# A change to a kernel

A Trainium2 kernel in raw Bass. Each change is traced through the code before it is run; then its result is given, and at the end why.

## The inputs

From the reference program:

~~~python
D_MODEL = 2048
BATCH = 1
SEQ = 256
DEPTH = 1
N_META = 16
CHUNK = 64
HG_CHUNK = 16
LEAD_PAD = CHUNK - N_META
EPS = 1e-6
NEG = -1e30
LB_FLOOR = 1e-30
HG_HEADS = 4
HG_KDIM = 128
HG_VDIM = 128
HG_KEY = HG_HEADS * HG_KDIM
HG_WIDTH = HG_HEADS * HG_VDIM
ML_HEADS = 4
ML_QK = 64
ML_V = 128
ML_QK_W = ML_HEADS * ML_QK
ML_WIDTH = ML_HEADS * ML_V
GATE_CAP = 15.0
SSM_HEADS = 16
SSM_HEADDIM = 64
SSM_WIDTH = SSM_HEADS * SSM_HEADDIM
SSM_STATE = 128
SSM_GROUPS = 4
SSM_BC = SSM_GROUPS * SSM_STATE
CONV_W = 4
CONV_CH = SSM_WIDTH + 2 * SSM_BC
D_MIX = HG_WIDTH + ML_WIDTH + SSM_WIDTH
IN_SPLITS = (HG_KEY, HG_KEY, HG_WIDTH, HG_WIDTH,
             ML_QK_W, ML_QK_W, ML_WIDTH, ML_WIDTH, ML_HEADS, ML_HEADS,
             SSM_WIDTH, CONV_CH, SSM_HEADS)
D_IN = sum(IN_SPLITS)
N_GROUPS_MOE = 4
EXPERTS_PER_GROUP = 8
N_EXPERTS = N_GROUPS_MOE * EXPERTS_PER_GROUP
TOP_K = 2
D_EXPERT = 512
MOE_BLOCK = 128
kernel_name = 'hymba_hgrn2_mlstm_ssd_hmoe'
~~~

The reference program's inputs, by name, type and shape:

~~~text
x: float32 [1, 256, 2048]
meta_tokens: float32 [16, 2048]
hg_lb_logits: float32 [1, 512]
norm_mix_w: float32 [1, 2048]
w_in: float32 [1, 2048, 6680]
hg_norm_w: float32 [1, 512]
ml_b_i: float32 [1, 4]
ml_b_f: float32 [1, 4]
ml_norm_w: float32 [1, 512]
ssm_conv_w: float32 [1, 4, 2048]
ssm_conv_b: float32 [1, 2048]
ssm_dt_bias: float32 [1, 16]
ssm_a_log: float32 [1, 16]
ssm_d: float32 [1, 16]
ssm_norm_w: float32 [1, 1024]
w_out: float32 [1, 2048, 2048]
norm_ffn_w: float32 [1, 2048]
moe_w_group: float32 [1, 2048, 4]
moe_b_group: float32 [1, 4]
moe_w_router: float32 [1, 4, 2048, 8]
moe_b_router: float32 [1, 4, 8]
moe_w1: float32 [1, 32, 2048, 512]
moe_w3: float32 [1, 32, 2048, 512]
moe_w2: float32 [1, 32, 512, 2048]
final_norm_w: float32 [2048]
~~~

## The kernel

This version passes the check below. Parts that the changes do not touch are left out, as marked.

~~~python
import numpy as np
import concourse.bass as bass
from concourse import mybir
from contextlib import ExitStack
class Steps:
    def __init__(self, eng, sem):
        self.eng, self.sem, self.n, self.reg, self.per = eng, sem, 0, None, 0
    def link(self, ins):
        ins.then_inc(self.sem, 1)
        self.n += 1
        self.eng.wait_ge(self.sem, self.n if self.reg is None else self.reg * self.per + self.n)
    def enter(self, reg, per):
        self.reg, self.per, self.before = reg, per, self.n
    def leave(self, passes):
        assert self.n - self.before == self.per, (self.n - self.before, self.per)
        self.n = self.before + self.per * passes
        self.reg = None
def hymba_moe_layer(nc, x, meta_tokens, hg_lb_logits, norm_mix_w, w_in, hg_norm_w, ml_b_i, ml_b_f,
                    ml_norm_w, ssm_conv_w, ssm_conv_b, ssm_dt_bias, ssm_a_log, ssm_d, ssm_norm_w,
                    w_out, norm_ffn_w, moe_w_group, moe_b_group, moe_w_router, moe_b_router,
                    moe_w1, moe_w3, moe_w2, final_norm_w, out):
    f32 = mybir.dt.float32
    i32 = mybir.dt.int32
    u32 = mybir.dt.uint32
    ALU = mybir.AluOpType
    ACT = mybir.ActivationFunctionType
    AX = mybir.AxisListType
    P = 128
    D = x.shape[2]
    NM = meta_tokens.shape[0]
    SEQ = x.shape[1]
    T = NM + SEQ
    KD = D // P
    TT = [(t, min(P, T - t)) for t in range(0, T, P)]
    NT = len(TT)
    TL = TT[-1][1]
    EPS = 1e-6
    HGH, MLH, SSH, SSG = 4, ml_b_i.shape[1], ssm_d.shape[1], 4
    MLQ = 64
    CONVW = ssm_conv_w.shape[1]
    GRP, EPG = moe_w_router.shape[1], moe_w_router.shape[3]
    NE = GRP * EPG
    FE = moe_w1.shape[3]
    KF = FE // P
    CAP = 64
    NB = -(-T // CAP)
    NOV = (2 * T) // (CAP + 1)
    NC_ = NB * NE
    C_IF = 3584
    C_Z = C_IF + 2 * MLH
    C_DT = C_Z + 3072
    CH = 256
    NG = 2 * MLH + SSH
    NFD = MLH + SSH
    Z0, X0, B0, C0 = 0, 8, 16, 20
    HQ, HF, HV, HG_, MQ, MK, MV, MO = 24, 28, 32, 36, 40, 42, 44, 48
    NP_ = 52
    MIXED = [HG_ + i for i in range(4)] + [MO + i for i in range(4)] + [Z0 + i for i in range(8)]
    PM, PF, PH_, PL, PS, PW, PB = 0, 16, 32, 36, 40, 48, 112
    SLOT = 4096
    NSLOT = 6
    WS0, WS1, WD = 272, 144, TL
    PW_ = WS0 + WS1 + WD
    ctx = ExitStack()
    with ctx:
        def sb(name, shape, dt=f32):
            return ctx.enter_context(nc.sbuf_tensor(name, shape, dt))
        def sem(name):
            return ctx.enter_context(nc.semaphore(name))
        ring = sb("ring", [P, NSLOT * SLOT])
        hT = sb("hT", [P, KD, T])
        uT = sb("uT", [P, KD, T])
        proj = sb("proj", [P, NP_, T])
        pflat = proj[:, :, :].rearrange("p a t -> p (a t)")
        def slot(j):
            return ring[:, j * SLOT:(j + 1) * SLOT]
        def wchunk(j):
            return slot(j).rearrange("p (k c) -> p k c", k=KD)
        xin = ring[:, 4 * SLOT:4 * SLOT + NT * D].rearrange("p (a d) -> p a d", a=NT)
        at = [2 * SLOT]
        def scr(n):
            at[0] += n
            assert at[0] <= NSLOT * SLOT
            return ring[:, at[0] - n:at[0]]
# ... lines 85 to 90 left out
        CB = CBr.rearrange("p (g c) -> p g c", g=4)
# ... lines 92 to 98 left out
        W = [Wb[:, i * 4 * T:(i + 1) * 4 * T].rearrange("p (h t) -> p h t", h=4) for i in range(2)]
# ... lines 100 to 102 left out
        ident = sb("ident", [P, P])
        ones = sb("ones", [P, T])
        before = sb("before", [P, P])
        mcaus = sb("mcaus", [P, PW_])
        LV = [1, 2, 4, 8, 16, 32, 64]
        mlev = sb("mlev", [P, len(LV), P])
        par_rows = CBr[:, 0:P]
        lb_rows = CBr[:, P:2 * P]
# ... lines 111 to 113 left out
        par = sb("par", [P, P + 4])
        lb4 = sb("lb4", [P, 4, 4])
        wg = sb("wg", [P, KD, NG])
        wr = sb("wr", [P, KD, 36])
# ... lines 118 to 120 left out
        gcols = sb("gcols", [NFD, 4])
        ss3 = sb("ss3", [P, NT])
        rs3 = sb("rs3", [P, NT])
        dg = EPb[:, 0:NT * P].rearrange("p (a c) -> p a c", a=NT)
        Rb = sb("Rb", [P, T])
# ... lines 126 to 132 left out
        pb = [ctx.enter_context(nc.psum_tensor(f"bank{i}", [P, 512], f32)) for i in range(8)]
        moff = [0]
        def mo(n):
            moff[0] += n
            assert moff[0] <= NP_ * T
            return pflat[:, moff[0] - n:moff[0]]
# ... lines 139 to 152 left out
        def ro(n):
            rat[0] += n
            assert rat[0] <= NP_ * T
            return pflat[:, rat[0] - n:rat[0]]
# ... lines 157 to 166 left out
        u2d = nc.dram_tensor("tokens_normed", (2 * T, 1024), f32, kind="Internal").ap()
        yd = nc.dram_tensor("expert_rows", (4 * T, 1024), f32, kind="Internal").ap()
        LH = LV + [P, 2 * P]
        NLEV = len(LH)
        LWID = [T if h <= 8 or h == 2 * P else 2 * P for h in LH]
        PAR_DMAS = 11
        HEADS_AT = [[e for e in range(SSH) if 3 + e * 12 // SSH == u] for u in range(16)]
        LEVELS_AT = [[-1, 0], [1, 2], [3, 4], [5, 6], [7, 8]]
        s = {n: sem(n) for n in (
            "lg_T rs2 iotas gmax pairs ranks gmax_e rhs_used rhs_ready idx_ready ov_ready x_in "
            "gatew_in in_a in_b in_ev h_ps y_ps y_out f_done out_sem pool_steps consts pool_waited "
            "xT_ps col_x xs_in col_y y_act y_dve ys_out y_free u2_out act_steps conv_done par_in "
            "routerw_in params_zeroed gate_cols_in rms_ready lb_diff lb_exp alog_exp x_T x_ev "
            "gi_ready gcols_ready li_ready fd_x fd_tanh fd_e em_t em_exp in_tile conv_acc xv_T "
            "xv_ev e_ready e_exp sq_ready sum_ready rs_ready ssm_gated hsig hg_gate hlin hln hv_T "
            "hv_ev lv_d lv_e ml_e ml_exp ml_o ml_abs ml_h mo_gate hg_done sq_acc sq2 u2T_ready "
            "sum2 t_ps t_ev h2_ps h2_ev fw_in xT_ev h_ev hT_ps silu_ev f_sum f_rs dve_steps "
            "diag_ready par_T par_ev R_ready uT_ready gf_ready g_rows g_col g_colev cb_ready cb_ev "
            "bc_ready y_ready pt_ready y_ev lv_ps lv_w lvd_ps lv_ev ho_ps ho_ev ml_ps ml_pt "
            "norm_done lg_ready lg_ev xT_ev2 hT_ready"
        ).split()}
        yt_in = [sem(f"token_rows_in{tb}") for tb in range(2)]
        m_in = [sem(f"expert_in{j}") for j in range(NSLOT)]
        m_free = {j: sem(f"expert_free{j}") for j in (0, 1, 2, 4)}
        LG = GRP + NE
# ... lines 192 to 196 left out
        L = ro(NT * LG).rearrange("p (a c) -> p a c", a=NT)
# ... lines 198 to 204 left out
        OH = ro(NT * 2 * NE).rearrange("p (a j e) -> p a j e", a=NT, j=2)
# ... lines 206 to 214 left out
        F_ = ro(NC_ - NE)
        O_ = ro(NC_ - NE)
        S_ = ro(NC_ - NE)
        Sj = ro(NC_ - NE)
        ovf = ro(4 * NOV).rearrange("p (a c) -> p a c", a=4)
        def routing(dve, V, step):
            def bc(ap, shape):
                return ap.to_broadcast(shape)
# ... lines 223 to 251 left out
            V.tensor_tensor(rt_ex[:, :, GRP:GRP + 1], me_[:, :, 1:2], me_[:, :, 0:1], ALU.subtract).then_inc(s["gmax"], 1)
# ... lines 253 to 259 left out
            V.tensor_tensor(chosen, OH[:, :, 0, :], OH[:, :, 1, :], ALU.add).then_inc(s["pairs"], 1)
# ... lines 261 to 303 left out
            V.tensor_copy(idx_x[:, :], idxf[:, 0, :])
            V.tensor_copy(idx_y[:, :], idxf[:, 1, :]).then_inc(s["idx_ready"], 1)
        AHEAD = 4
        def further_passes(V, step, part):
# ... lines 308 to 320 left out
            if part == AHEAD - 1:
                V.tensor_copy(ov_x[:, :], ovf[:, 0, :])
                V.tensor_copy(ov_y[:, :], ovf[:, 1, :])
                V.tensor_copy(ov_w[:, :], ovf[:, 2, :])
                V.tensor_copy(ov_e[:, :], ovf[:, 3, :]).then_inc(s["ov_ready"], 1)
        nc_block = ctx.enter_context(nc.Block())
        block = nc_block
        SC = [(0, 0, 0, T), (WS0, 1, P, T - P), (WS0 + WS1, 2, 2 * P, TL)]
        def columns(w, c):
            return w[0, :, bass.ds(c, CH)].rearrange("(k p) c -> p k c", p=P)
        @block.sync
        def _(sp):
            sp.dma_start(xin[0:NM, 0, :], meta_tokens[:, :]).then_inc(s["x_in"], 16)
            sp.dma_start(xin[NM:P, 0, :], x[0, 0:P - NM, :]).then_inc(s["x_in"], 16)
            sp.dma_start(xin[:, 1, :], x[0, P - NM:2 * P - NM, :]).then_inc(s["x_in"], 16)
            sp.dma_start(xin[0:TL, 2, :], x[0, 2 * P - NM:SEQ, :]).then_inc(s["x_in"], 16)
            sp.dma_start(wg[:, :, 0:2 * MLH],
                         w_in[0, :, C_IF:C_Z].rearrange("(k p) c -> p k c", p=P)).then_inc(s["gatew_in"], 16)
            sp.dma_start(wg[:, :, 2 * MLH:NG],
                         w_in[0, :, C_DT:C_DT + SSH].rearrange("(k p) c -> p k c", p=P)).then_inc(s["gatew_in"], 16)
            for w, first, passes, base in ((w_in, C_Z, 6, 0), (w_in, 0, 7, 6), (w_out, 0, 4, 13)):
                with sp.Fori(0, passes) as i:
                    for a, landed in enumerate((s["in_a"], s["in_b"])):
                        sp.wait_ge(s["in_ev"], i * 4 + (4 * base + 2 * a + 2))
                        sp.dma_start(wchunk(a), columns(w, i * (2 * CH) + (first + a * CH))).then_inc(landed, 16)
            def expert_weights(n, e):
                for j in range(NSLOT):
                    if j == 4:
                        sp.wait_ge(s["in_ev"], 4 * 17 + 4)
                    sp.wait_ge({3: s["h_ps"], 5: s["y_ps"]}[j] if j in (3, 5) else m_free[j], n + 1)
                    if j < 4:
                        w = (moe_w1, moe_w3)[j % 2]
                        src = w[0, bass.ds(e, 1), (j // 2) * 1024:(j // 2 + 1) * 1024, :].rearrange(
                            "e (k p) f -> p (e k) f", p=P)
                        dst = slot((j + 2) % 6).rearrange("p (k f) -> p k f", f=FE)
                    else:
                        src = moe_w2[0, bass.ds(e, 1), (j - 4) * 256:(j - 3) * 256, :].rearrange(
                            "e (k p) d -> p (e k) d", p=P)
                        dst = slot(j - 4).rearrange("p (k d) -> p k d", d=D)
                    sp.dma_start(dst, src).then_inc(m_in[j], 16)
            with sp.Fori(0, NE) as i:
                expert_weights(i, i)
            sp.wait_ge(s["ov_ready"], 1)
            count = sp.value_load(ov_n[0:1, 0:1], min_val=0, max_val=NOV)
            with sp.If(count > 0):
                with sp.Fori(0, count) as i:
                    e = sp.value_load(ov_e[0:1, bass.ds(i, 1)], min_val=0, max_val=NE - 1)
                    expert_weights(i + NE, e)
            for tb in range(2):
                if tb == 0:
                    sp.wait_ge(s["y_out"], 1)
                sp.dma_start(slot(tb).rearrange("p (j d) -> p j d", j=2),
                             yd[(NM + tb * P) * 4:(NM + (tb + 1) * P) * 4, :].rearrange(
                                 "(t j h) d -> t j (h d)", j=2, h=2)).then_inc(yt_in[tb], 16)
            for tb in range(2):
                sp.wait_ge(s["f_done"], tb + 1)
                sp.dma_start(out[0, tb * P:(tb + 1) * P, :], slot(tb)[:, 0:D]).then_inc(s["out_sem"], 16)
            sp.wait_ge(s["out_sem"], 32)
        @block.gpsimd
        def _(pool):
            V = nc.gpsimd
            step = Steps(pool, s["pool_steps"])
            V.memset(ones[:, :], 1.0)
            V.memset(ident[:, :], 0.0)
            V.memset(mcaus[:, :], 1.0)
            V.memset(mlev[:, :, :], 0.0)
            V.memset(before[:, :], 1.0)
            step.link(V.memset(sel[0:NFD, :, :], 0.0))
            V.affine_select(out=ident[:, :], in_=ident[:, :], compare_op=ALU.not_equal, fill=1.0, base=0,
                            pattern=[[-1, P]], channel_multiplier=1)
            V.affine_select(out=before[:, :], in_=before[:, :], compare_op=ALU.is_gt, fill=0.0, base=0,
                            pattern=[[1, P]], channel_multiplier=-1)
            for c, n in ((0, P), (WS0, P), (WS0 + WS1, TL)):
# ... lines 394 to 397 left out
            for li, h in enumerate(LV):
# ... lines 399 to 402 left out
                last = V.affine_select(out=m, in_=m, compare_op=ALU.is_ge, fill=0.0, base=h - 1,
                                       pattern=[[2 * h, P // (2 * h)], [0, h]], channel_multiplier=-1)
            last.then_inc(s["consts"], 1)
            pool.wait_ge(s["in_ev"], 4 * 17 + 4)
            V.iota(io_e, pattern=[[1, NE]], base=0, channel_multiplier=0, allow_small_or_imprecise_dtypes=True)
            V.iota(io_s, pattern=[[0, 2], [1, CAP]], base=0, channel_multiplier=0,
# ... lines 409 to 414 left out
            step.link(V.memset(half[64:P, :], 1.0))
            V.memset(xs, 0.0).then_inc(s["iotas"], 1)
            last_half, last_row = pool.to_reg(2 * T - 1), pool.to_reg(4 * T - 1)
            def waited():
                pool.sem_inc(s["pool_waited"], 1)
            def gather(m, col, freed=None):
                if freed is not None:
                    pool.wait_ge(s["xT_ps"], freed)
                    waited()
                V.tensor_copy(xcol[:, :], col).then_inc(s["col_x"], 1)
                pool.wait_ge(s["col_x"], m + 1)
                waited()
                V.indirect_dma_start(out=xs, out_offset=None, in_=u2d[:, :],
                                     in_offset=bass.IndirectOffsetOnAxis(ap=xcol[:, 0:1], axis=0),
                                     bounds_check=last_half, oob_is_err=False).then_inc(s["xs_in"], 16)
            def scatter(n, col):
                V.tensor_copy(ycol[:, :], col).then_inc(s["col_y"], 1)
                pool.wait_ge(s["col_y"], n + 1)
                pool.wait_ge(s["y_act"], n + 1)
                pool.wait_ge(s["y_dve"], n + 1)
                waited()
                V.indirect_dma_start(out=yd[:, :],
                                     out_offset=bass.IndirectOffsetOnAxis(ap=ycol[:, 0:1], axis=0),
                                     in_=ysb, in_offset=None,
                                     bounds_check=last_row, oob_is_err=False).then_inc(s["ys_out"], 16)
                pool.wait_ge(s["ys_out"], n * 16 + 16)
                pool.sem_inc(s["y_free"], 1)
            pool.wait_ge(s["u2_out"], NT * 16)
            pool.wait_ge(s["idx_ready"], 1)
            pool.sem_inc(s["y_free"], 1)
            gather(0, idx_x[:, 0:1])
            with pool.Fori(0, NE) as i:
                gather(i + 1, idx_x[:, bass.ds(i + 1, 1)], i + 1)
                scatter(i, idx_y[:, bass.ds(i, 1)])
            pool.wait_ge(s["xs_in"], NE * 16 + 16)
            pool.wait_ge(s["ov_ready"], 1)
            count = pool.value_load(ov_n[0:1, 0:1], min_val=0, max_val=NOV)
            with pool.If(count > 0):
                with pool.Fori(0, count) as i:
                    gather(i + (NE + 1), ov_x[:, bass.ds(i, 1)], i + NE)
                    scatter(i + NE, ov_y[:, bass.ds(i, 1)])
            V.memset(xcol[:, :], 0).then_inc(s["y_out"], 1)
        @block.scalar
        def _(act):
            V = nc.scalar
            step = Steps(act, s["act_steps"])
            act.sem_inc(s["in_ev"], 4)
            act.sem_inc(s["conv_done"], 4)
# ... lines 463 to 473 left out
            for dst, src in par_dmas:
                act.dma_start(dst, src).then_inc(s["par_in"], 16)
            assert len(par_dmas) == PAR_DMAS
            act.dma_start(wr[:, :, 0:GRP], moe_w_group[0].rearrange("(k p) g -> p k g", p=P)).then_inc(s["routerw_in"], 16)
            for g in range(GRP):
                act.dma_start(wr[:, :, GRP + g * EPG:GRP + (g + 1) * EPG],
                              moe_w_router[0, g].rearrange("(k p) e -> p k e", p=P)).then_inc(s["routerw_in"], 16)
            act.wait_ge(s["params_zeroed"], 1)
            for dst, src in ((gcols[0:MLH, 0:1], ml_b_f), (gcols[MLH:NFD, 0:1], ssm_dt_bias),
                             (gcols[MLH:NFD, 1:2], ssm_a_log), (gcols[0:MLH, 2:3], ml_b_i)):
                act.dma_start(dst, src[0].rearrange("(r c) -> r c", c=1)).then_inc(s["gate_cols_in"], 16)
            act.wait_ge(s["x_in"], 64)
            junk = uT[:, 0:8, :].rearrange("p k t -> p (k t)")[:, 0:D]
            for a, (_, n) in enumerate(TT):
                if a:
                    act.wait_ge(s["act_steps"], step.n)
                step.link(V.activation(junk[0:n, :], xin[0:n, a, :], ACT.Square, accum_out=ss3[0:n, a:a + 1]))
            step.link(V.activation(rs3[:, :], ss3[:, :], ACT.Ln, scale=1.0 / D, bias=epsc[:, 0:1]))
            V.activation(rs3[:, :], rs3[:, :], ACT.Exp, scale=-0.5).then_inc(s["rms_ready"], 1)
            act.wait_ge(s["lb_diff"], 1)
            V.activation(lb4[:, 1, :], lb4[:, 0, :], ACT.Exp).then_inc(s["lb_exp"], 1)
            act.wait_ge(s["gate_cols_in"], 64)
            V.activation(gcols[:, 1:2], gcols[:, 1:2], ACT.Exp).then_inc(s["alog_exp"], 1)
            for k in range(KD):
                act.wait_ge(s["x_T"], k + 1)
                V.activation(hT[:, k, :], pb[k % 4][:, 0:T], ACT.Copy).then_inc(s["x_ev"], 1)
            act.wait_ge(s["gi_ready"], 1)
            act.wait_ge(s["gcols_ready"], 1)
            V.activation(gL[:, :], pb[4][0:MLH, 0:T], ACT.Tanh, scale=1.0 / 15, bias=gcols[0:MLH, 2:3]).then_inc(
                s["li_ready"], 1)
            act.wait_ge(s["fd_x"], 1)
# ... lines 505 to 509 left out
            V.activation(gZ[0:MLH, :], gZ[0:MLH, :], ACT.Exp, scale=-1.0).then_inc(s["em_exp"], 1)
            def tiles_out(i, base, func):
                for b in range(4):
                    act.wait_ge(s["in_tile"], i * 4 + (4 * base + b + 1))
                    V.activation(proj[:, bass.ds(i * 4 + (4 * base + b), 1), :].rearrange("p a t -> p (a t)"),
                                 pb[b][:, 0:T], func).then_inc(s["in_ev"], 1)
            def conv_out(i, b):
                act.wait_ge(s["conv_acc"], i * 4 + (b + 1))
                V.activation(proj[:, bass.ds(i * 4 + (X0 + b), 1), :].rearrange("p a t -> p (a t)"),
                             conv[b], ACT.Silu).then_inc(s["conv_done"], 1)
            with act.Fori(0, 2) as i:
                tiles_out(i, 0, ACT.Silu)
            tiles_out(0, 2, ACT.Copy)
            with act.Fori(0, 3) as i:
                tiles_out(i, 3, ACT.Copy)
                for b in range(4):
                    conv_out(i, b)
            def tile_out(g, func=ACT.Copy):
                act.wait_ge(s["in_tile"], g + 1)
                V.activation(proj[:, g, :], pb[g % 4][:, 0:T], func).then_inc(s["in_ev"], 1)
# ... lines 530 to 544 left out
            def squares(made, count, src, sq, groups, tiles):
                act.wait_ge(made, count)
                V.activation(sq[:, 0:groups * tiles, :], src, ACT.Square).then_inc(s["sq_ready"], 1)
            def inverse_rms(groups, tiles):
                for g in range(groups):
                    act.wait_ge(s["sum_ready"], 4 * norm_no[0] + g + 1)
                    last = V.activation(rs4[:, g, :], pb[4 + g][:, 0:T], ACT.Ln, scale=1.0 / (P * tiles),
                                        bias=epsc[:, 0:1])
                step.link(last)
                V.activation(rs4[:, :, :], rs4[:, :, :], ACT.Exp, scale=-0.5).then_inc(s["rs_ready"], 1)
                norm_no[0] += 1
# ... lines 556 to 566 left out
            def v_out(c):
                a, n = c % 3, TT[c % 3][1]
                act.wait_ge(s["hv_T"], c + 1)
                V.activation((hv, mv)[c // 3][0:n, a, :], pb[7][0:n, :], ACT.Copy).then_inc(s["hv_ev"], 1)
# ... lines 571 to 626 left out
            def expert(n, wcol):
                act.wait_ge(s["xT_ps"], n + 1)
                V.activation(xsT[:, 0:4, :, :].rearrange("p c h s -> p (c h s)"), pb[0][:, :],
                             ACT.Copy).then_inc(s["xT_ev"], 1)
                act.wait_ge(s["h_ps"], n + 2)
                V.activation(hs, pb[2][:, :], ACT.Copy).then_inc(s["h_ev"], 1)
                act.wait_ge(s["hT_ps"], n + 1)
                V.activation(ssb, hid_ps[:, :, 0:CAP], ACT.Silu).then_inc(s["silu_ev"], 1)
                act.wait_ge(s["y_ps"], n + 2)
                act.wait_ge(s["y_free"], n + 1)
                V.activation(ysb[:, 0:512], pb[4][:, :], ACT.Copy, scale=wcol).then_inc(s["y_act"], 1)
            with act.Fori(0, NE) as i:
                expert(i, idx_base[:, 2, bass.ds(i, 1)])
            act.wait_ge(s["ov_ready"], 1)
            count = act.value_load(ov_n[0:1, 0:1], min_val=0, max_val=NOV)
            with act.If(count > 0):
                with act.Fori(0, count) as i:
                    expert(i + NE, ov_w[:, bass.ds(i, 1)])
            for tb in range(2):
                act.wait_ge(s["f_sum"], tb + 1)
                step.link(V.activation(slot(tb)[:, D:2 * D], h2[:, tb, :], ACT.Square,
                                       accum_out=fss[:, tb:tb + 1]))
                step.link(V.activation(frs[:, tb:tb + 1], fss[:, tb:tb + 1], ACT.Ln, scale=1.0 / D,
                                       bias=epsc[:, 0:1]))
                V.activation(frs[:, tb:tb + 1], frs[:, tb:tb + 1], ACT.Exp, scale=-0.5).then_inc(s["f_rs"], 1)
        @block.vector
        def _(dve):
            V = nc.vector
            step = Steps(dve, s["dve_steps"])
            V.memset(epsc[:, :], EPS)
            V.memset(ss3[:, :], 1.0)
            V.memset(gcols[:, :], 0.0).then_inc(s["params_zeroed"], 1)
            dve.wait_ge(s["consts"], 1)
            dve.wait_ge(s["rms_ready"], 1)
            for a, (_, n) in enumerate(TT):
                last = V.tensor_scalar(dg[0:n, a, 0:n], ident[0:n, 0:n], rs3[0:n, a:a + 1], None, ALU.mult)
            last.then_inc(s["diag_ready"], 1)
            dve.wait_ge(s["par_T"], 1)
            V.tensor_copy(par[:, :], pb[7][:, 0:P + 4]).then_inc(s["par_ev"], 1)
            dve.wait_ge(s["par_ev"], 1)
            V.tensor_tensor(lb4[:, 0, :], par[:, P:P + 4], par[:, P:P + 4], ALU.subtract).then_inc(s["lb_diff"], 1)
            dve.wait_ge(s["lb_exp"], 1)
            step.link(V.reciprocal(lb4[:, 2, :], lb4[:, 1, :]))
            step.link(V.tensor_tensor(lb4[:, 0, :], lb4[:, 1, :], lb4[:, 2, :], ALU.mult))
# ... lines 671 to 675 left out
            step.link(V.tensor_copy(dcol[64:P, :], dB[64:P, :].rearrange("p (c r) -> p c r", r=2)[:, :, 1]))
            dve.wait_ge(s["alog_exp"], 1)
            V.tensor_scalar(gcols[:, 1:2], gcols[:, 1:2], -1.0, None, ALU.mult)
            V.tensor_scalar(gcols[:, 2:3], gcols[:, 2:3], 1.0 / 15, None, ALU.mult).then_inc(s["gcols_ready"], 1)
            dve.wait_ge(s["R_ready"], 1)
            step.link(V.tensor_copy(Rb[:, :], pb[6][:, 0:T]))
            for k in range(KD):
                dve.wait_ge(s["x_ev"], k + 1)
                V.scalar_tensor_tensor(uT[:, k, :], hT[:, k, :], par[:, PM + k:PM + k + 1], Rb[:, :],
                                       ALU.mult, ALU.mult).then_inc(s["uT_ready"], 1)
            dve.wait_ge(s["gf_ready"], 1)
            dve.wait_ge(s["gcols_ready"], 1)
            V.tensor_scalar(gX[:, :], pb[5][0:NFD, 0:T], gcols[:, 0:1], None, ALU.add).then_inc(s["fd_x"], 1)
            dve.wait_ge(s["fd_tanh"], 1)
            V.tensor_scalar(gX[0:MLH, :], gX[0:MLH, :], -15.0, None, ALU.mult).then_inc(s["fd_x"], 1)
# ... lines 691 to 707 left out
            dve.wait_ge(s["em_exp"], 1)
            V.tensor_scalar(gZ[0:MLH, :], gZ[0:MLH, :], 1e37, None, ALU.min).then_inc(s["g_rows"], 1)
            dve.wait_ge(s["g_col"], 1)
            for a, (_, n) in enumerate(TT):
                last = V.tensor_copy(colc[0:n, a, :], pb[6][0:n, 64 * a:64 * a + 2 * NFD + MLH])
# ... lines 713 to 720 left out
                    def tap(j):
                        return par[:, bass.ds(i * 4 + (PW + 16 * j + b), 1)]
# ... lines 723 to 740 left out
            def ssm_decay(e):
                dve.wait_ge(s["bc_ready"], e + 1)
                for c, a, t, n in SC:
                    r = TT[a][1]
                    last = V.tensor_scalar(E2[0:r, e % 2, c:c + n], pb[4 + e % 2][0:r, t:t + n],
                                           colc[0:r, a, MLH + e:MLH + e + 1], 0.0, ALU.subtract, ALU.min)
                last.then_inc(s["e_ready"], 1)
            def ssm_scores(e):
                dve.wait_ge(s["e_exp"], e + 1)
                if e >= 2:
                    dve.wait_ge(s["y_ready"], e - 1)
                for c, a, t, n in SC:
                    r = TT[a][1]
                    last = V.scalar_tensor_tensor(P2[0:r, e % 2, c:c + n], E2[0:r, e % 2, c:c + n],
                                                  colc[0:r, a, NFD + MLH + e:NFD + MLH + e + 1],
                                                  CB[0:r, e // 4, c:c + n], ALU.mult, ALU.mult)
                last.then_inc(s["pt_ready"], 1)
            def ssm_out(c):
                dve.wait_ge(s["y_ready"], 2 * c + 2)
                V.scalar_tensor_tensor(proj[:, X0 + c, :], proj[:, X0 + c, :], dcol[:, c:c + 1],
                                       pb[6 + c % 2][:, 0:T], ALU.mult, ALU.add).then_inc(s["y_ev"], 1)
                dve.wait_ge(s["y_ev"], c + 1)
                return V.tensor_tensor(proj[:, Z0 + c, :], proj[:, Z0 + c, :], proj[:, X0 + c, :], ALU.mult)
# ... lines 764 to 772 left out
            def group_norm(src, dst, gate, groups, tiles, pcol):
                dve.wait_ge(s["rs_ready"], norm_no[0] + 1)
                for c in range(groups * tiles):
                    last = V.scalar_tensor_tensor(dst(c), src(c), par[:, pcol + c:pcol + c + 1],
                                                  rs4[:, c // tiles, :], ALU.mult, ALU.mult)
                if gate is not None:
                    step.link(last)
                    for c in range(groups * tiles):
                        last = V.tensor_tensor(gate(c), gate(c), dst(c), ALU.mult)
                norm_no[0] += 1
                return last
# ... lines 784 to 798 left out
            def halves(t, l):
                h = LH[l]
                if l == NLEV - 1:
                    return t[:, :, 0:2 * P], t[:, :, 2 * P:T]
                if h <= 8:
                    v = t.rearrange("p a (b r h) -> p (a b) r h", r=2, h=h)
                    return v[:, :, 0, :], v[:, :, 1, :]
                v = t[:, :, 0:2 * P].rearrange("p a (b r h) -> p a b r h", r=2, h=h)
                return v[:, :, :, 0, :], v[:, :, :, 1, :]
            def level_diff(l):
                if l >= 2:
                    dve.wait_ge(s["lv_ps"], l - 1)
                h = LH[l]
                cl, cr = halves(cumT, l)
                wl, wr_ = halves(W[l % 2], l)
                ref = cl[:, :, h - 1:h] if len(cl.shape) == 3 else cl[:, :, :, h - 1:h]
                V.tensor_tensor(wl, ref.to_broadcast(list(cl.shape)), cl, ALU.subtract)
                V.tensor_tensor(wr_, cr, ref.to_broadcast(list(cr.shape)), ALU.subtract).then_inc(s["lv_d"], 1)
            def level_scale(l):
                dve.wait_ge(s["lv_e"], l + 1)
                wl, wr_ = halves(W[l % 2], l)
                kl, _ = halves(proj[:, HF:HF + 4, :], l)
                _, qr = halves(proj[:, HQ:HQ + 4, :], l)
                V.tensor_tensor(wl, wl, kl, ALU.mult)
                V.tensor_tensor(wr_, wr_, qr, ALU.mult).then_inc(s["lv_w"], 1)
# ... lines 824 to 895 left out
                    V.tensor_tensor(v, v, pb[b][:, 0:T], ALU.add).then_inc(s["in_ev"], 1)
# ... lines 897 to 903 left out
            def expert(n, wcol):
                dve.wait_ge(s["xT_ps"], n + 1)
                V.tensor_copy(xsT[:, 4:8, :, :].rearrange("p c h s -> p (c h s)"), pb[1][:, :]).then_inc(
                    s["xT_ev2"], 1)
                dve.wait_ge(s["silu_ev"], n + 1)
                V.tensor_tensor(hTb, ssb, hid_ps[:, :, CAP:2 * CAP], ALU.mult).then_inc(s["hT_ready"], 1)
                dve.wait_ge(s["y_ps"], n + 2)
                dve.wait_ge(s["y_free"], n + 1)
                V.tensor_scalar(ysb[:, 512:1024], pb[5][:, :], wcol, None, ALU.mult).then_inc(s["y_dve"], 1)
# ... lines 913 to 915 left out
            with dve.Fori(AHEAD, NE) as i:
                expert(i, idx_base[:, 2, bass.ds(i, 1)])
            dve.wait_ge(s["ov_ready"], 1)
            count = dve.value_load(ov_n[0:1, 0:1], min_val=0, max_val=NOV)
            with dve.If(count > 0):
                with dve.Fori(0, count) as i:
                    expert(i + NE, ov_w[:, bass.ds(i, 1)])
            dve.wait_ge(s["h2_ev"], 8)
            for tb in range(2):
                dve.wait_ge(yt_in[tb], 16)
                y = slot(tb).rearrange("p (j d) -> p j d", j=2)
                step.link(V.tensor_tensor(h2[:, tb, :], h2[:, tb, :], y[:, 0, :], ALU.add))
                V.tensor_tensor(h2[:, tb, :], h2[:, tb, :], y[:, 1, :], ALU.add).then_inc(s["f_sum"], 1)
            dve.wait_ge(s["fw_in"], 16)
            for tb in range(2):
                dve.wait_ge(s["f_rs"], tb + 1)
                V.scalar_tensor_tensor(slot(tb)[:, 0:D], h2[:, tb, :], frs[:, tb:tb + 1], fw,
                                       ALU.mult, ALU.mult).then_inc(s["f_done"], 1)
        @block.tensor
        def _(pe):
            V = nc.tensor
            def product(outs, pairs, start=True, stop=True):
                n = len(pairs)
                for j, (a, b) in enumerate(pairs):
                    last = V.matmul(outs, a, b, start=start and j == 0, stop=stop and j == n - 1)
                return last
            pe.wait_ge(s["consts"], 1)
            pe.wait_ge(s["par_in"], PAR_DMAS * 16)
            V.transpose(pb[7][:, 0:P], par_rows[:, :], ident[:, :])
            V.transpose(pb[7][:, P:P + 4], lb_rows[0:4, :], ident[0:4, 0:4]).then_inc(s["par_T"], 1)
            pe.wait_ge(s["x_in"], 64)
            pe.wait_ge(s["diag_ready"], 1)
            for a, (t, n) in enumerate(TT):
                last = V.matmul(pb[6][:, t:t + n], ones[0:n, 0:P], dg[0:n, a, 0:n], start=True, stop=True)
            last.then_inc(s["R_ready"], 1)
            for k in range(KD):
                if k >= 4:
                    pe.wait_ge(s["x_ev"], k - 3)
                for a, (t, n) in enumerate(TT):
                    last = V.transpose(pb[k % 4][:, t:t + n], xin[0:n, a, k * P:(k + 1) * P], ident[0:n, 0:n])
                last.then_inc(s["x_T"], 1)
            pe.wait_ge(s["uT_ready"], KD)
            pe.wait_ge(s["gatew_in"], 32)
            product(pb[4][0:MLH, 0:T], [(wg[:, k, 0:MLH], uT[:, k, :]) for k in range(KD)]).then_inc(s["gi_ready"], 1)
            product(pb[5][0:NFD, 0:T], [(wg[:, k, MLH:NG], uT[:, k, :]) for k in range(KD)]).then_inc(s["gf_ready"], 1)
            def project(passes, base, rhs):
                with pe.Fori(0, passes) as i:
                    for a, landed in enumerate((s["in_a"], s["in_b"])):
                        pe.wait_ge(landed, i * 16 + (base + 1) * 16)
                        for b in range(2):
                            pe.wait_ge(s["in_ev"], i * 4 + (4 * base + 2 * a + b + 1))
                            product(pb[2 * a + b][:, 0:T],
                                    [(wchunk(a)[:, k, b * P:(b + 1) * P], rhs(k)) for k in range(KD)]).then_inc(
                                        s["in_tile"], 1)
            def uT_k(k):
                return uT[:, k, :]
            def tile(g):
                if g % 2 == 0:
                    pe.wait_ge((s["in_a"], s["in_b"])[g // 2 % 2], 16 * (g // 4 + 1))
                pe.wait_ge(s["in_ev"], g + 1)
                product(pb[g % 4][:, 0:T], [(wchunk(g // 2 % 2)[:, k, g % 2 * P:(g % 2 + 1) * P], uT[:, k, :])
                                            for k in range(KD)]).then_inc(s["in_tile"], 1)
            project(2, 0, uT_k)
            pe.wait_ge(s["g_rows"], 1)
            for a, (t, n) in enumerate(TT):
                V.transpose(pb[6][0:n, 64 * a:64 * a + NFD], gX[:, t:t + n], ident[0:NFD, 0:NFD])
                V.transpose(pb[6][0:n, 64 * a + NFD:64 * a + 2 * NFD], gA[:, t:t + n], ident[0:NFD, 0:NFD])
                last = V.transpose(pb[6][0:n, 64 * a + 2 * NFD:64 * a + 2 * NFD + MLH], gL[:, t:t + n],
                                   ident[0:MLH, 0:MLH])
            last.then_inc(s["g_col"], 1)
            project(4, 2, uT_k)
            def by_token(dst_bank, tile0, tiles, a):
                t, n = TT[a]
                for j in range(tiles):
                    last = V.transpose(dst_bank[0:n, j * P:(j + 1) * P], proj[:, tile0 + j, t:t + n], ident[:, :])
                return last
            def row(bank, r, rows, src):
                return V.matmul(bank[:, 0:T], sel[0:rows, r, :], src[0:rows, :], start=True, stop=True)
            def causal(out_, v, scores):
                for j, (c, a, t, n) in enumerate(SC):
                    r = TT[a][1]
                    last = V.matmul(out_[:, t:t + n], v(a, r), scores(r, c, n), start=j == 0, stop=j == NT - 1)
                return last
# ... lines 999 to 1006 left out
            def ssm_row(e):
                if e >= 2:
                    pe.wait_ge(s["e_ready"], e - 1)
                row(pb[4 + e % 2], MLH + e, NFD, gX).then_inc(s["bc_ready"], 1)
# ... lines 1011 to 1036 left out
            def norm_sums(sq, groups, tiles, banks):
                pe.wait_ge(s["sq_ready"], norm_no[0] + 1)
                for g in range(groups):
                    product(pb[banks + g][:, 0:T],
                            [(ones[:, 0:P], sq[:, g * tiles + j, :]) for j in range(tiles)]).then_inc(s["sum_ready"], 1)
                norm_no[0] += 1
# ... lines 1043 to 1046 left out
            def v_by_token(c):
                if c:
                    pe.wait_ge(s["hv_ev"], c)
                by_token(pb[7], (HV, MV)[c // 3], 4, c % 3).then_inc(s["hv_T"], 1)
# ... lines 1051 to 1118 left out
            pe.sem_inc(s["h_ps"], 1)
            pe.sem_inc(s["y_ps"], 1)
# ... lines 1121 to 1207 left out
_INS = ['x', 'meta_tokens', 'hg_lb_logits', 'norm_mix_w', 'w_in', 'hg_norm_w', 'ml_b_i', 'ml_b_f', 'ml_norm_w',
        'ssm_conv_w', 'ssm_conv_b', 'ssm_dt_bias', 'ssm_a_log', 'ssm_d', 'ssm_norm_w', 'w_out', 'norm_ffn_w',
        'moe_w_group', 'moe_b_group', 'moe_w_router', 'moe_b_router', 'moe_w1', 'moe_w3', 'moe_w2', 'final_norm_w']
_OUTS = [((1, 256, 2048), 'float32')]
def kernel(**inputs):
# ... lines 1213 to 1218 left out
    for name in _INS:
        a = _np.ascontiguousarray(inputs[name])
        arrays[f"in_{name}_dram"] = a
        args.append(nc.dram_tensor(f"in_{name}_dram", a.shape, _mybir.dt.from_np(a.dtype), kind="ExternalInput").ap())
    for i, (shape, dtype) in enumerate(_OUTS):
        dt = _mybir.dt.from_np(_np.dtype(dtype))
        args.append(nc.dram_tensor(f"out_{i}_dram", shape, dt, kind="ExternalOutput").ap())
# ... lines 1226 to 1229 left out
~~~

## The check

Each version is built for the chip and then run in the instruction-level simulator with its race detector on. The run must end, and the outputs must be finite and agree with the reference within bounds. A version can fail by a data race, a semaphore race, a deadlock, NaN or inf, wrong values, a read of memory that it has not written, or a refusal by the build. The simulator fills memory that was never written with NaN and refuses most reads of bytes that still belong to an earlier tile. The race detector takes semaphore waits and drains, with what follows from them, as order. Queue order serves between TensorE's matmuls and transposes, except in the row-tile case below; on another engine it does not order a compute instruction's write after an earlier compute instruction's read, whatever the distance. It also counts as data races, when nothing orders them, two engines on one PSUM bank and 32-partition quadrant, reads included; two matmuls from different row tiles of one tiling mode into one bank and quadrant; and two Pool instructions in which different Q7 cores both read or both write the same 16 partitions, the cores being counted from each operand's start partition. A wait on an engine's compute instruction covers its earlier compute instructions. Most reads of SBUF or PSUM bytes last written under another tensor's name are refused, padding included.

## Change 1, to the kernel above

~~~diff
--- before.py
+++ after.py
@@ -173,18 +173,19 @@
         HEADS_AT = [[e for e in range(SSH) if 3 + e * 12 // SSH == u] for u in range(16)]
         LEVELS_AT = [[-1, 0], [1, 2], [3, 4], [5, 6], [7, 8]]
         s = {n: sem(n) for n in (
-            "lg_T rs2 iotas gmax pairs ranks gmax_e rhs_used rhs_ready idx_ready ov_ready x_in "
-            "gatew_in in_a in_b in_ev h_ps y_ps y_out f_done out_sem pool_steps consts pool_waited "
-            "xT_ps col_x xs_in col_y y_act y_dve ys_out y_free u2_out act_steps conv_done par_in "
-            "routerw_in params_zeroed gate_cols_in rms_ready lb_diff lb_exp alog_exp x_T x_ev "
+            "lg_T rs2 iotas gmax pairs ranks gmax_e rhs_used rhs_ready idx_ready ov_ready gatew_in "
+            "routerw_in in_a in_b in_ev h_ps y_ps y_out f_done out_sem pool_steps ident_ready "
+            "consts pool_waited xT_ps col_x xs_in col_y y_act y_dve ys_out y_free u2_out act_steps "
+            "conv_done par_in rms_ready params_zeroed gate_cols_in lb_diff lb_exp alog_exp "
             "gi_ready gcols_ready li_ready fd_x fd_tanh fd_e em_t em_exp in_tile conv_acc xv_T "
             "xv_ev e_ready e_exp sq_ready sum_ready rs_ready ssm_gated hsig hg_gate hlin hln hv_T "
             "hv_ev lv_d lv_e ml_e ml_exp ml_o ml_abs ml_h mo_gate hg_done sq_acc sq2 u2T_ready "
-            "sum2 t_ps t_ev h2_ps h2_ev fw_in xT_ev h_ev hT_ps silu_ev f_sum f_rs dve_steps "
-            "diag_ready par_T par_ev R_ready uT_ready gf_ready g_rows g_col g_colev cb_ready cb_ev "
-            "bc_ready y_ready pt_ready y_ev lv_ps lv_w lvd_ps lv_ev ho_ps ho_ev ml_ps ml_pt "
+            "sum2 t_ps t_ev h2_ps h2_ev fw_in xT_ev h_ev hT_ps silu_ev f_sum f_rs dve_steps x_T "
+            "x_ev par_T par_ev diag_ready R_ready uT_ready gf_ready g_rows g_col g_colev cb_ready "
+            "cb_ev bc_ready y_ready pt_ready y_ev lv_ps lv_w lvd_ps lv_ev ho_ps ho_ev ml_ps ml_pt "
             "norm_done lg_ready lg_ev xT_ev2 hT_ready"
         ).split()}
+        X_IN = [(sem(f"tokens_in{a}"), 2 if a == 0 else 1) for a in range(NT)]
         yt_in = [sem(f"token_rows_in{tb}") for tb in range(2)]
         m_in = [sem(f"expert_in{j}") for j in range(NSLOT)]
         m_free = {j: sem(f"expert_free{j}") for j in (0, 1, 2, 4)}
@@ -330,15 +331,21 @@
             return w[0, :, bass.ds(c, CH)].rearrange("(k p) c -> p k c", p=P)
         @block.sync
         def _(sp):
-            sp.dma_start(xin[0:NM, 0, :], meta_tokens[:, :]).then_inc(s["x_in"], 16)
-            sp.dma_start(xin[NM:P, 0, :], x[0, 0:P - NM, :]).then_inc(s["x_in"], 16)
-            sp.dma_start(xin[:, 1, :], x[0, P - NM:2 * P - NM, :]).then_inc(s["x_in"], 16)
-            sp.dma_start(xin[0:TL, 2, :], x[0, 2 * P - NM:SEQ, :]).then_inc(s["x_in"], 16)
+            sp.dma_start(xin[0:NM, 0, :], meta_tokens[:, :]).then_inc(X_IN[0][0], 16)
+            sp.dma_start(xin[NM:P, 0, :], x[0, 0:P - NM, :]).then_inc(X_IN[0][0], 16)
+            sp.dma_start(xin[:, 1, :], x[0, P - NM:2 * P - NM, :]).then_inc(X_IN[1][0], 16)
+            sp.dma_start(xin[0:TL, 2, :], x[0, 2 * P - NM:SEQ, :]).then_inc(X_IN[2][0], 16)
             sp.dma_start(wg[:, :, 0:2 * MLH],
                          w_in[0, :, C_IF:C_Z].rearrange("(k p) c -> p k c", p=P)).then_inc(s["gatew_in"], 16)
             sp.dma_start(wg[:, :, 2 * MLH:NG],
                          w_in[0, :, C_DT:C_DT + SSH].rearrange("(k p) c -> p k c", p=P)).then_inc(s["gatew_in"], 16)
             for w, first, passes, base in ((w_in, C_Z, 6, 0), (w_in, 0, 7, 6), (w_out, 0, 4, 13)):
+                if base == 6:
+                    sp.dma_start(wr[:, :, 0:GRP],
+                                 moe_w_group[0].rearrange("(k p) g -> p k g", p=P)).then_inc(s["routerw_in"], 16)
+                    for g in range(GRP):
+                        sp.dma_start(wr[:, :, GRP + g * EPG:GRP + (g + 1) * EPG],
+                                     moe_w_router[0, g].rearrange("(k p) e -> p k e", p=P)).then_inc(s["routerw_in"], 16)
                 with sp.Fori(0, passes) as i:
                     for a, landed in enumerate((s["in_a"], s["in_b"])):
                         sp.wait_ge(s["in_ev"], i * 4 + (4 * base + 2 * a + 2))
@@ -381,13 +388,13 @@
             V = nc.gpsimd
             step = Steps(pool, s["pool_steps"])
             V.memset(ones[:, :], 1.0)
-            V.memset(ident[:, :], 0.0)
+            step.link(V.memset(ident[:, :], 0.0))
+            V.affine_select(out=ident[:, :], in_=ident[:, :], compare_op=ALU.not_equal, fill=1.0, base=0,
+                            pattern=[[-1, P]], channel_multiplier=1).then_inc(s["ident_ready"], 1)
             V.memset(mcaus[:, :], 1.0)
             V.memset(mlev[:, :, :], 0.0)
             V.memset(before[:, :], 1.0)
             step.link(V.memset(sel[0:NFD, :, :], 0.0))
-            V.affine_select(out=ident[:, :], in_=ident[:, :], compare_op=ALU.not_equal, fill=1.0, base=0,
-                            pattern=[[-1, P]], channel_multiplier=1)
             V.affine_select(out=before[:, :], in_=before[:, :], compare_op=ALU.is_gt, fill=0.0, base=0,
                             pattern=[[1, P]], channel_multiplier=-1)
             for c, n in ((0, P), (WS0, P), (WS0 + WS1, TL)):
@@ -474,29 +481,22 @@
             for dst, src in par_dmas:
                 act.dma_start(dst, src).then_inc(s["par_in"], 16)
             assert len(par_dmas) == PAR_DMAS
-            act.dma_start(wr[:, :, 0:GRP], moe_w_group[0].rearrange("(k p) g -> p k g", p=P)).then_inc(s["routerw_in"], 16)
-            for g in range(GRP):
-                act.dma_start(wr[:, :, GRP + g * EPG:GRP + (g + 1) * EPG],
-                              moe_w_router[0, g].rearrange("(k p) e -> p k e", p=P)).then_inc(s["routerw_in"], 16)
-            act.wait_ge(s["params_zeroed"], 1)
-            for dst, src in ((gcols[0:MLH, 0:1], ml_b_f), (gcols[MLH:NFD, 0:1], ssm_dt_bias),
-                             (gcols[MLH:NFD, 1:2], ssm_a_log), (gcols[0:MLH, 2:3], ml_b_i)):
-                act.dma_start(dst, src[0].rearrange("(r c) -> r c", c=1)).then_inc(s["gate_cols_in"], 16)
-            act.wait_ge(s["x_in"], 64)
             junk = uT[:, 0:8, :].rearrange("p k t -> p (k t)")[:, 0:D]
             for a, (_, n) in enumerate(TT):
+                act.wait_ge(X_IN[a][0], 16 * X_IN[a][1])
                 if a:
                     act.wait_ge(s["act_steps"], step.n)
                 step.link(V.activation(junk[0:n, :], xin[0:n, a, :], ACT.Square, accum_out=ss3[0:n, a:a + 1]))
             step.link(V.activation(rs3[:, :], ss3[:, :], ACT.Ln, scale=1.0 / D, bias=epsc[:, 0:1]))
             V.activation(rs3[:, :], rs3[:, :], ACT.Exp, scale=-0.5).then_inc(s["rms_ready"], 1)
+            act.wait_ge(s["params_zeroed"], 1)
+            for dst, src in ((gcols[0:MLH, 0:1], ml_b_f), (gcols[MLH:NFD, 0:1], ssm_dt_bias),
+                             (gcols[MLH:NFD, 1:2], ssm_a_log), (gcols[0:MLH, 2:3], ml_b_i)):
+                act.dma_start(dst, src[0].rearrange("(r c) -> r c", c=1)).then_inc(s["gate_cols_in"], 16)
             act.wait_ge(s["lb_diff"], 1)
             V.activation(lb4[:, 1, :], lb4[:, 0, :], ACT.Exp).then_inc(s["lb_exp"], 1)
             act.wait_ge(s["gate_cols_in"], 64)
             V.activation(gcols[:, 1:2], gcols[:, 1:2], ACT.Exp).then_inc(s["alog_exp"], 1)
-            for k in range(KD):
-                act.wait_ge(s["x_T"], k + 1)
-                V.activation(hT[:, k, :], pb[k % 4][:, 0:T], ACT.Copy).then_inc(s["x_ev"], 1)
             act.wait_ge(s["gi_ready"], 1)
             act.wait_ge(s["gcols_ready"], 1)
             V.activation(gL[:, :], pb[4][0:MLH, 0:T], ACT.Tanh, scale=1.0 / 15, bias=gcols[0:MLH, 2:3]).then_inc(
@@ -656,15 +656,25 @@
             V.memset(epsc[:, :], EPS)
             V.memset(ss3[:, :], 1.0)
             V.memset(gcols[:, :], 0.0).then_inc(s["params_zeroed"], 1)
-            dve.wait_ge(s["consts"], 1)
+            for k in range(KD):
+                dve.wait_ge(s["x_T"], k + 1)
+                V.tensor_copy(hT[:, k, :], pb[k % 4][:, 0:T]).then_inc(s["x_ev"], 1)
+            dve.wait_ge(s["par_T"], 1)
+            V.tensor_copy(par[:, :], pb[7][:, 0:P + 4]).then_inc(s["par_ev"], 1)
+            dve.wait_ge(s["par_ev"], 1)
+            V.tensor_tensor(lb4[:, 0, :], par[:, P:P + 4], par[:, P:P + 4], ALU.subtract).then_inc(s["lb_diff"], 1)
+            dve.wait_ge(s["ident_ready"], 1)
             dve.wait_ge(s["rms_ready"], 1)
             for a, (_, n) in enumerate(TT):
                 last = V.tensor_scalar(dg[0:n, a, 0:n], ident[0:n, 0:n], rs3[0:n, a:a + 1], None, ALU.mult)
             last.then_inc(s["diag_ready"], 1)
-            dve.wait_ge(s["par_T"], 1)
-            V.tensor_copy(par[:, :], pb[7][:, 0:P + 4]).then_inc(s["par_ev"], 1)
-            dve.wait_ge(s["par_ev"], 1)
-            V.tensor_tensor(lb4[:, 0, :], par[:, P:P + 4], par[:, P:P + 4], ALU.subtract).then_inc(s["lb_diff"], 1)
+            dve.wait_ge(s["R_ready"], 1)
+            step.link(V.tensor_copy(Rb[:, :], pb[6][:, 0:T]))
+            for k in range(KD):
+                dve.wait_ge(s["x_ev"], k + 1)
+                V.scalar_tensor_tensor(uT[:, k, :], hT[:, k, :], par[:, PM + k:PM + k + 1], Rb[:, :],
+                                       ALU.mult, ALU.mult).then_inc(s["uT_ready"], 1)
+            dve.wait_ge(s["consts"], 1)
             dve.wait_ge(s["lb_exp"], 1)
             step.link(V.reciprocal(lb4[:, 2, :], lb4[:, 1, :]))
             step.link(V.tensor_tensor(lb4[:, 0, :], lb4[:, 1, :], lb4[:, 2, :], ALU.mult))
@@ -677,12 +687,6 @@
             dve.wait_ge(s["alog_exp"], 1)
             V.tensor_scalar(gcols[:, 1:2], gcols[:, 1:2], -1.0, None, ALU.mult)
             V.tensor_scalar(gcols[:, 2:3], gcols[:, 2:3], 1.0 / 15, None, ALU.mult).then_inc(s["gcols_ready"], 1)
-            dve.wait_ge(s["R_ready"], 1)
-            step.link(V.tensor_copy(Rb[:, :], pb[6][:, 0:T]))
-            for k in range(KD):
-                dve.wait_ge(s["x_ev"], k + 1)
-                V.scalar_tensor_tensor(uT[:, k, :], hT[:, k, :], par[:, PM + k:PM + k + 1], Rb[:, :],
-                                       ALU.mult, ALU.mult).then_inc(s["uT_ready"], 1)
             dve.wait_ge(s["gf_ready"], 1)
             dve.wait_ge(s["gcols_ready"], 1)
             V.tensor_scalar(gX[:, :], pb[5][0:NFD, 0:T], gcols[:, 0:1], None, ALU.add).then_inc(s["fd_x"], 1)
@@ -939,25 +943,30 @@
                 for j, (a, b) in enumerate(pairs):
                     last = V.matmul(outs, a, b, start=start and j == 0, stop=stop and j == n - 1)
                 return last
-            pe.wait_ge(s["consts"], 1)
-            pe.wait_ge(s["par_in"], PAR_DMAS * 16)
-            V.transpose(pb[7][:, 0:P], par_rows[:, :], ident[:, :])
-            V.transpose(pb[7][:, P:P + 4], lb_rows[0:4, :], ident[0:4, 0:4]).then_inc(s["par_T"], 1)
-            pe.wait_ge(s["x_in"], 64)
-            pe.wait_ge(s["diag_ready"], 1)
-            for a, (t, n) in enumerate(TT):
-                last = V.matmul(pb[6][:, t:t + n], ones[0:n, 0:P], dg[0:n, a, 0:n], start=True, stop=True)
-            last.then_inc(s["R_ready"], 1)
+            pe.wait_ge(s["ident_ready"], 1)
+            for landed, dmas in X_IN:
+                pe.wait_ge(landed, 16 * dmas)
             for k in range(KD):
                 if k >= 4:
                     pe.wait_ge(s["x_ev"], k - 3)
                 for a, (t, n) in enumerate(TT):
                     last = V.transpose(pb[k % 4][:, t:t + n], xin[0:n, a, k * P:(k + 1) * P], ident[0:n, 0:n])
                 last.then_inc(s["x_T"], 1)
-            pe.wait_ge(s["uT_ready"], KD)
+            pe.wait_ge(s["par_in"], PAR_DMAS * 16)
+            V.transpose(pb[7][:, 0:P], par_rows[:, :], ident[:, :])
+            V.transpose(pb[7][:, P:P + 4], lb_rows[0:4, :], ident[0:4, 0:4]).then_inc(s["par_T"], 1)
+            pe.wait_ge(s["diag_ready"], 1)
+            for a, (t, n) in enumerate(TT):
+                last = V.matmul(pb[6][:, t:t + n], ones[0:n, 0:P], dg[0:n, a, 0:n], start=True, stop=True)
+            last.then_inc(s["R_ready"], 1)
+            pe.wait_ge(s["consts"], 1)
             pe.wait_ge(s["gatew_in"], 32)
-            product(pb[4][0:MLH, 0:T], [(wg[:, k, 0:MLH], uT[:, k, :]) for k in range(KD)]).then_inc(s["gi_ready"], 1)
-            product(pb[5][0:NFD, 0:T], [(wg[:, k, MLH:NG], uT[:, k, :]) for k in range(KD)]).then_inc(s["gf_ready"], 1)
+            for k in range(KD):
+                pe.wait_ge(s["uT_ready"], k + 1)
+                in_gate = V.matmul(pb[4][0:MLH, 0:T], wg[:, k, 0:MLH], uT[:, k, :], start=k == 0, stop=k == KD - 1)
+                others = V.matmul(pb[5][0:NFD, 0:T], wg[:, k, MLH:NG], uT[:, k, :], start=k == 0, stop=k == KD - 1)
+            in_gate.then_inc(s["gi_ready"], 1)
+            others.then_inc(s["gf_ready"], 1)
             def project(passes, base, rhs):
                 with pe.Fori(0, passes) as i:
                     for a, landed in enumerate((s["in_a"], s["in_b"])):
~~~

### Trace

1. The hunks in order.
   - Semaphore names: `x_in` goes, `ident_ready` comes, and `X_IN` adds three semaphores with DMA counts 2, 1, 1.
   - SP: the four `xin` loads increment `X_IN[0..2]`. The five `wr` loads move here, before the base 6 passes.
   - Pool: the `ident` memset gets its own link and its `affine_select` increments `ident_ready`. The memsets of `mcaus`, `mlev`, `before` and `sel` follow.
   - ACT: the `wr` loads leave. The `params_zeroed` wait and the `gcols` loads move below the RMS activations. Each Square waits on its own tile. The `hT` evacuation leaves.
   - DVE: it evacuates `pb[0..3]` into `hT`, then does `par`, `lb_diff`, `dg`, `Rb` and `uT`. The `consts` wait moves after them.
   - PE: the token transposes come first, then `par` in `pb[7]`, R in `pb[6]`, and the gate products interleaved in `pb[4]` and `pb[5]`.

2. Semaphores of the loads. `X_IN[0]` receives two DMAs, and its waiters use 16*2 = 32. `X_IN[1]` and `X_IN[2]` receive one each, with waits of 16. Each wait is for the full sum, so no partial count of two DMAs in flight can satisfy it. The Trainium skill's DMA page says that only the full increment means landed data, and these waits honour it. The net growth is three semaphores.

3. Router weights on SP. The count into `routerw_in` is still 1 + GRP = 5 DMAs, 80 in all. `wr` is its own tensor, `[P, KD, 36]`, and its columns 0:4 and 4:36 are all covered. A DMA into SBUF from the SP queue is legal. These loads are issued after six passes that wait on `in_ev`, which ACT raises as it evacuates PE's tiles, without the router weights as far as the printed lines show. The readers' lines are left out.

4. Pool. `step.link(V.memset(ident...))` is link 1, so Pool waits `pool_steps` >= 1, which also covers the earlier `ones` memset. The `affine_select` on `ident` then follows a completed memset. Link 2, on `sel`, gives value 2 and covers `mcaus`, `mlev` and `before` ahead of their selects. PE now reads `ones` for R after `ident_ready` instead of `consts`. Is `ones` ordered? Its memset completed before the select that increments `ident_ready`, so yes.

5. ACT, the tile squares. The old order was `act.wait_ge(s["params_zeroed"], 1)`, then the `gcols` DMAs, then the activations. The new order starts with `act.wait_ge(X_IN[a][0], 16 * X_IN[a][1])` and issues `accum_out=ss3[0:n, a:a + 1]` at once. The DVE code still has `V.memset(epsc[:, :], EPS)`, `V.memset(ss3[:, :], 1.0)`, then `V.memset(gcols...)` incrementing `params_zeroed`. That semaphore therefore stood for three buffers: `gcols`, `ss3` and `epsc`.

6. Question: does anything else order ACT after those two memsets?
   - At a = 0, ACT waits for `X_IN[0]` = 32. Those increments come from SP's first two DMAs, which precede every wait on SP and depend on nothing from DVE.
   - At a = 1 and 2 it waits for `X_IN[1]` and `X_IN[2]` = 16, likewise free of DVE, and for `act_steps` 1 and 2, its own.
   - The Ln that follows reads `ss3[:, :]` and `bias=epsc[:, 0:1]` after `act_steps` = 3 only.
   - The Exp then raises `rms_ready`. The `params_zeroed` wait stands after it.
   - The earlier ACT lines shown are two `sem_inc`s on itself and the `par_dmas` loop, with no wait. Lines 463 to 473 before that loop are left out and are not guessed at. No printed line there waits on DVE.

   So the ACT write of `ss3[0:128, 0]` and DVE's memset of all of `ss3` are a write and a write with no order. The Ln's reads of `epsc` and of the rows of `ss3[:, 2]` beyond TL = 16 are likewise unordered with the memsets.

7. Does timing excuse it? The memsets are DVE's first instructions and the token DMA takes at least about 2 µs, so the values would normally come out right. Between two engines the check counts order through semaphore waits and drains only, so likely timing does not remove the report. The Trainium skill's overview also says that engines run in parallel and meet only through semaphores. Since the memsets probably land first, NaN from `epsc` is not the expected symptom.

8. The DVE evacuation. For k = 0..3, banks 0..3 are fresh. At k = 4 PE waits `x_ev` >= 1, which DVE raises after copying bank 0. At k = 15 it waits `x_ev` >= 12, after k = 11 freed bank 3. The three transposes per k write columns 0:128, 128:256 and 256:272 of one bank, with no accumulation to lose. DVE and PE therefore never share a bank there.

9. `uT`. Junk in `uT[:, 0:8]` is written by the Squares. DVE writes `uT` after `R_ready`, which follows `diag_ready`, which follows `rms_ready`, hence after the Squares. `hT` chunk k is read after `x_ev` >= k + 1, DVE's own increments. `par` is read after `par_ev`. `Rb` is linked. All closed.

10. PE gate products. Matmul k waits `uT_ready` >= k + 1, up to 16. The groups in `pb[4]` and `pb[5]` are open together, but in different banks, so the k = 0 `start` in one leaves the other's written-bits alone. `gi_ready` rides on the last `pb[4]` matmul and `gf_ready` on the last `pb[5]` one. `project` then reuses banks 0..3 after `uT_ready` = 16, which follows all DVE copies.

11. A cycle? DVE needs `x_T`, then `par_T`, then `rms_ready`. PE needs `ident_ready`, `X_IN` and `x_ev`, then `par_in`, then `diag_ready`. ACT raises `rms_ready` before waiting on `lb_diff`, and DVE raises `lb_diff` before it needs `rms_ready`. `lb_exp` and `alog_exp` follow from ACT after `lb_diff` and `gate_cols_in` = 64, whose DMAs are issued after `params_zeroed`. No wait closes a loop.

12. Weighing. The reordering on PE, DVE, Pool and SP holds. The one fault is the moved `params_zeroed` wait, which leaves `ss3` and `epsc` unordered between DVE and ACT on every schedule. The first pair met should be the Square's `accum_out` into `ss3` against DVE's memset of `ss3`. The remaining doubt is ACT's lines 463 to 473. The forecast is a data race.

Verdict before the run: it fails with a data race (chance of passing: 6 in 100).

### Result

The version failed with a data race.

~~~text
RaceCondition: Single-core race (core 0)
WRITE(ss3) without proper synchronization with prior op WRITE(ss3) which is DVE instruction #2, but this WRITE is only synchronized with DVE instructions through #0.
Prior Instruction I-1015 : DVE Memset out=[dt.float32@ss3_set:[[3, 128], [1, 3]]] mode=Const constant=1065353216 
Current Instruction I-417 : ACT Activation wait:S[tokens_in0]>=32 out=[dt.float32@uT_set:[[4352, 128], [1, 2048]], dt.float32@ss3_set:[[3, 128], [1, 1]]] in=[dt.float32@ring_set+16384:[[24576, 128], [1, 2048]], 0, 1, 0] func=ActivationFunctionType.Square  update:S[act_steps]++1
~~~

## Trying a fix

Steps 5 and 6 found this fault. DVE instruction #2 is the memset of `ss3`; I-417 is the first Square, waiting only on `tokens_in0` >= 32, hence DVE #0. ACT needs `params_zeroed` >= 1 before the Squares; that also covers `epsc`. The `gcols` loads can stay late.

~~~diff
--- before.py
+++ after.py
@@ -482,4 +482,5 @@
                 act.dma_start(dst, src).then_inc(s["par_in"], 16)
             assert len(par_dmas) == PAR_DMAS
+            act.wait_ge(s["params_zeroed"], 1)
             junk = uT[:, 0:8, :].rearrange("p k t -> p (k t)")[:, 0:D]
             for a, (_, n) in enumerate(TT):
@@ -490,5 +491,4 @@
             step.link(V.activation(rs3[:, :], ss3[:, :], ACT.Ln, scale=1.0 / D, bias=epsc[:, 0:1]))
             V.activation(rs3[:, :], rs3[:, :], ACT.Exp, scale=-0.5).then_inc(s["rms_ready"], 1)
-            act.wait_ge(s["params_zeroed"], 1)
             for dst, src in ((gcols[0:MLH, 0:1], ml_b_f), (gcols[MLH:NFD, 0:1], ssm_dt_bias),
                              (gcols[MLH:NFD, 1:2], ssm_a_log), (gcols[0:MLH, 2:3], ml_b_i)):
~~~

The increment rides on DVE's third memset, so the wait covers `epsc`, `ss3` and `gcols` before the Squares, the Ln and the later `gcols` loads. DVE raises it before any wait of its own, so no cycle arises, and no count changes. A race that the first report hid, perhaps around the moved router loads or in left-out lines, remains possible, but the printed chains of `x_T`, `x_ev`, `rms_ready` and `uT_ready` close, so a pass is likely. Chance of passing: 89 in 100.

The patched version passed the check.

The run confirms that one wait, ahead of the first Square, closes the reported race and that nothing hidden behind it fails the check; the patched version was not run on a chip. The patch cures the fault. It gives up only the freedom of the Squares to start before DVE's three memsets are done. The `gcols` loads stay behind the RMS activations. The other hunks passed together, and none was tested alone.

## Why change 1 failed

The deciding rule is the check's: a wait on an engine's compute instruction covers its earlier compute instructions. Before the change, the `params_zeroed` wait ahead of the Squares therefore protected `ss3` and `epsc` too, though the increment rides on the memset of `gcols`.

The Trainium skill's overview says that engines synchronize only through semaphores, so the hazard is real on a chip: a late memset would overwrite the sum with 1.0. Actual damage is unlikely.

The trace in hindsight. The trace's forecast of a data race was right. Steps 5 and 6 decided it and hold: `params_zeroed` stood for three buffers, and the token loads carry no order with DVE. The result names the pair that step 12 put first. Step 6's doubt over the left-out lines before the `par_dmas` loop is settled, since the message shows no order with DVE's memsets. The patched version passes with the orders of steps 8 to 11 unchanged, which supports them.

To carry over. When a wait is moved down past other work, list every earlier instruction of the signalling engine that it covered, not only the buffer its name suggests, and check each access that now comes before it for another wait that orders it.
